# A change to a kernel

A Trainium2 kernel in raw Bass. Each change is traced through the code before it is run; then its result is given, and at the end why.

## The inputs

From the reference program:

~~~python
D_MODEL = 1024
BATCH = 1
SEQ = 1024
DEPTH = 1
NSA_HEADS = 8
NSA_KV_GROUPS = 2
NSA_HEAD_DIM = 64
NSA_WIDTH = NSA_HEADS * NSA_HEAD_DIM
NSA_KV_DIM = NSA_KV_GROUPS * NSA_HEAD_DIM
CMP_LEN = 32
CMP_STRIDE = 16
CMP_HIDDEN = 64
SEL_BLOCK = 64
SEL_TOPK = 16
WINDOW = 512
Q_BLOCK = 128
FORCE_BONUS = 1.0e4
MLSTM_HEADS = 4
MLSTM_HEAD_DIM = 128
MLSTM_WIDTH = MLSTM_HEADS * MLSTM_HEAD_DIM
MLSTM_CONV = 4
MLSTM_CHUNK = 64
IN_SIZES = (NSA_WIDTH, NSA_KV_DIM, NSA_KV_DIM, NSA_KV_DIM, NSA_KV_DIM, NSA_KV_DIM, NSA_KV_DIM, NSA_HEADS * 3,
            MLSTM_WIDTH, MLSTM_WIDTH, MLSTM_WIDTH, MLSTM_WIDTH, MLSTM_HEADS, MLSTM_HEADS)
D_IN = 3360
MIX_WIDTH = NSA_WIDTH + MLSTM_WIDTH
MEM_LEN = 256
MEM_HEADS = 4
MEM_HEAD_DIM = D_MODEL // MEM_HEADS
D_FF = 2816
FFN_CONV = 3
EPS = 1e-6
kernel_name = 'hymba_nsa_mlstm_convffn_block'
~~~

The reference program's inputs, by name, type and shape:

~~~text
x: float32 [1, 1024, 1024]
mem: float32 [1, 256, 1024]
g_mix: float32 [1, 1024]
w_in: float32 [1, 1024, 3360]
cmp_pos_k: float32 [1, 32, 64]
cmp_w1_k: float32 [1, 2048, 64]
cmp_w2_k: float32 [1, 64, 64]
cmp_pos_v: float32 [1, 32, 64]
cmp_w1_v: float32 [1, 2048, 64]
cmp_w2_v: float32 [1, 64, 64]
mlstm_conv_w: float32 [1, 4, 1024]
mlstm_b_i: float32 [1, 4]
mlstm_b_f: float32 [1, 4]
g_head_nsa: float32 [1, 512]
g_head_mlstm: float32 [1, 512]
w_out: float32 [1, 1024, 1024]
g_mem_q: float32 [1, 1024]
g_mem_kv: float32 [1, 1024]
w_mem_q: float32 [1, 1024, 1024]
w_mem_k: float32 [1, 1024, 1024]
w_mem_v: float32 [1, 1024, 1024]
w_mem_o: float32 [1, 1024, 1024]
g_ffn: float32 [1, 1024]
w_up: float32 [1, 1024, 5632]
ffn_conv_w: float32 [1, 3, 5632]
w_down: float32 [1, 2816, 1024]
g_final: float32 [1024]
~~~

## The kernel

This version passes the check below. Parts that the changes do not touch are left out, as marked.

~~~python
from contextlib import ExitStack, contextmanager
import concourse.bass as bass
from concourse import mybir
FP32 = mybir.dt.float32
FP32R = mybir.dt.float32r
ACT = mybir.ActivationFunctionType
ALU = mybir.AluOpType
AX = mybir.AxisListType
P = 128
D = 1024
SEQ = 1024
KT = D // P
TT = SEQ // P
HALF = 512
NH, G, DH = 8, 2, 64
CMP_LEN, CMP_STRIDE, CMP_HID = 32, 16, 64
NCMP = (SEQ - CMP_LEN) // CMP_STRIDE + 1
WT = 512 // P
MH, MDH, TAPS = 4, 128, 4
MEMT = 256 // P
MEM = 256
XH, XDH = 4, 256
FF = 2816
FT = FF // P
FTAPS = 3
EPS = 1e-6
NEG = -1e30
C_Q, C_KC, C_VC, C_KS, C_VS, C_KW, C_VW, C_GT = 0, 512, 640, 768, 896, 1024, 1152, 1280
C_MQ, C_MK, C_MV, C_MO, C_MI, C_MF = 1304, 1816, 2328, 2840, 3352, 3356
R_I, R_F = 32, 64
PARAM_LOADS = 18
JOB_ORDER = [(k % TT, k // TT) for k in range(2 * TT)]
FIRST_KV = 11 + 4 * MH + KT
TILES = FIRST_KV + 4 * KT + 3 * FT
JOBS = 2 * 2 * TT
def job_of(j):
    return (j // (2 * TT), *JOB_ORDER[j % (2 * TT)])
def comes_first(j):
    u, i, br = job_of(j)
    return JOB_ORDER.index((i, br)) < JOB_ORDER.index((i, 1 - br))
def has_second(j):
    _, i, br = job_of(j)
    return br == 1 or i >= 4
X_ORDER = [("s", 0), ("s", 1), ("s", 2), ("s", 3), ("t", 0), ("s", 4), ("s", 5), ("t", 2),
           ("s", 6), ("s", 7), ("t", 4), ("t", 6)]
JOBS_1 = sum(has_second(j) for j in range(JOBS))
class Tally:
    def __init__(self, sem, step=1):
        self.sem, self.step, self.n, self.loops = sem, step, 0, []
    def add(self, k=1):
        self.n += k
    def value(self, behind=0):
        v = (self.n - behind) * self.step
        assert v > 0
        for i, per in self.loops:
            v = i * (per * self.step) + v
        return v
    def past(self, k):
        return bool(self.loops) or self.n > k
    def next(self):
        self.n += 1
        return self.value()
    def up(self, k=1):
        self.n += k
        return self.step * k
@contextmanager
def engine_loop(eng, turns, per_turn):
    with eng.Fori(0, turns) as i:
        began = {t: t.n for t, _ in per_turn}
        for t, per in per_turn:
            t.loops.append((i, per))
        yield i
        off = [(t.sem, t.n - began[t], per) for t, per in per_turn if t.n - began[t] != per]
        assert not off, off
        for t, per in per_turn:
            t.loops.pop()
            t.n = began[t] + per * turns
def build(nc, x, mem, g_mix, w_in, cmp_pos_k, cmp_w1_k, cmp_w2_k, cmp_pos_v, cmp_w1_v, cmp_w2_v,
# ... lines 79 to 81 left out
    with ctx:
        KB = 1024
        BASE = 16 * KB + 128
        END = 229344
        def at(name, offset, shape, dt=FP32):
            size = 4
            for s in shape[1:]:
                size *= s
            assert BASE + offset + size <= END, (name, BASE + offset + size - END)
            return nc.alloc_sbuf_tensor_at(name, shape, dt, offset=BASE + offset)
        cursor = [0]
        def keep(name, shape, dt=FP32):
            size = 4
            for s in shape[1:]:
                size *= s
            t = at(name, cursor[0], shape, dt)
            cursor[0] += (size + 31) // 32 * 32
            return t
# ... lines 100 to 106 left out
        N_GAIN, N_CM, N_POS, N_CF = 6 * KT, TAPS * 2 * MH, 2 * CMP_LEN, FTAPS * 2 * FT
# ... lines 108 to 110 left out
        G_MIX, G_HEAD, G_MQ, G_MKV, G_FFN, G_FIN = range(6)
        conv_m = par[:, N_GAIN:N_GAIN + N_CM].rearrange("p (t k) -> p t k", t=TAPS)
        pos = par[:, N_GAIN + N_CM:N_GAIN + N_CM + N_POS].rearrange("p (a l) -> p a l", a=2)
        conv_f = par[:, N_GAIN + N_CM + N_POS:].rearrange("p (t k) -> p t k", t=FTAPS)
        PAR_TILES = [(N_GAIN + N_CM, 0), (N_POS, N_GAIN + N_CM), (2 * 2 * FT, N_GAIN + N_CM + N_POS),
                     (2 * FT, N_GAIN + N_CM + N_POS + 2 * 2 * FT)]
        bias_if = keep("bias_if", [MH, 2])
        gate_sig = keep("gate_sig", [P, TT, NH * 3])
        log_in = keep("log_in", [P, TT, MH])
        den_floor = keep("den_floor", [P, TT, MH])
        ssq = keep("ssq", [P, TT, NH + MH])
        rstd = keep("rstd", [P, TT, NH + MH])
        sums = keep("sums", [P, 8])
        shift = keep("shift", [P, 8])
        coef = keep("coef", [P, 8])
        fw = keep("fw", [P, 2, FTAPS])
        col = keep("col", [P, 4, TT])
        mmask = keep("mmask", [P, P])
        FREE = cursor[0]
        x_tok = at("x_tok", FREE, [P, TT, D])
        junk = at("junk", FREE + 32 * KB, [P, D])
        nq = at("nq", FREE, [P, NH // 2, SEQ])
        w1 = at("w1", FREE, [P, 2, CMP_LEN, CMP_HID])
        k_a = [at(f"k_a{br}", FREE + (16 + 16 * br) * KB, [P, G, SEQ], FP32R) for br in range(2)]
        k_b = [at(f"k_b{br}", FREE + (24 + 16 * br) * KB, [P, G, SEQ], FP32R) for br in range(2)]
        v_tok = at("v_tok", FREE + 48 * KB, [P, 2, TT, P])
        o_nsa = at("o_nsa", FREE + 56 * KB, [P, TT, NH * DH])
        g_rows = at("g_rows", FREE + 56 * KB, [NH * 3, SEQ])
        g_i = at("g_i", FREE + 60 * KB, [MH, SEQ])
        g_f = at("g_f", FREE + 64 * KB, [MH, SEQ])
        g_t = at("g_t", FREE + 68 * KB, [MH, SEQ])
        m_rows = at("m_rows", FREE + 72 * KB, [MH, SEQ])
        o = FREE + 76 * KB
        kc_a = at("kc_a", o, [P, G, DH], FP32R)
        kc_b = at("kc_b", o + 512, [P, G, DH], FP32R)
        vc = at("vc", o + 1024, [DH, G, DH])
        ident_r = at("ident_r", o + 1536, [P, P], FP32R)
        mask_diag = at("mask_diag", o + 2048, [P, P], FP32R)
        mask_edge = at("mask_edge", o + 2560, [P, P], FP32R)
        mask_cmp = at("mask_cmp", o + 3072, [P, TT, DH], FP32R)
        keep_cmp = at("keep_cmp", o + 5120, [P, 1])
        gate_h = at("gate_h", o + 5376, [P, 2, TT, 3])
        r = o + 5632
# ... lines 154 to 159 left out
        q_st = [at(f"q_st{u}", r + 4 * KB * u, [P, SEQ], FP32R) for u in range(2)]
# ... lines 161 to 207 left out
        ps = ctx.enter_context(nc.psum_tensor("ps", [P, 8, HALF], FP32))
        ps_flat = ps[:, :, :].rearrange("p b n -> p (b n)")
        names = {}
        for name in ("chunk_done chunk_freed tile_started weights_split w_loaded0 w_loaded1 w_hi_made gate_cols pool_chain "
# ... lines 212 to 218 left out
            names[name] = ctx.enter_context(nc.semaphore(name))
        for i in range(TT):
            names[f"x_loaded{i}"] = ctx.enter_context(nc.semaphore(f"x_loaded{i}"))
        class View:
            def __init__(self):
                self.t = {}
            def __call__(self, name, step=1):
                if name not in self.t:
                    self.t[name] = Tally(names[name], step)
                return self.t[name]
        whole = lambda m: m[tuple([slice(None)] * len(m.shape))]
        block = ctx.enter_context(nc.Block())
        rows = lambda g, s=1: slice(DH * g, DH * g + DH)
# ... lines 232 to 239 left out
            def load(weights, k_tiles=True):
                s = weights_split.n % 2
                weights_split.add(1)
                if weights_split.past(2):
                    sp.wait_ge(weights_split.sem, weights_split.value(2))
                if k_tiles:
                    sp.dma_start(w_raw[s][:, :].rearrange("p (k m) -> p k m", k=KT),
                                               weights.rearrange("(k p) m -> p k m", p=P)).then_inc(
                                                   loaded[s].sem, loaded[s].up())
                else:
                    sp.dma_start(w_raw[s][:, :], weights).then_inc(loaded[s].sem, loaded[s].up())
            def w_loop(turns, tiles):
                return engine_loop(sp, turns, [(weights_split, tiles), (loaded[0], tiles // 2), (loaded[1], tiles // 2)])
# ... lines 253 to 275 left out
            def load_all(weights):
                with w_loop(KT // 2, 2) as i:
                    for u in range(2):
                        load(weights[:, bass.ds(i * (2 * P) + u * P, P)])
# ... lines 280 to 346 left out
            def split_pairs(turns, with_high=True):
                per = [(loaded[0], 1), (loaded[1], 1), (weights_split, 2), (tile_started, 2),
                       (w_hi_made, 2) if with_high else (kv_hi_made, 2)]
                with engine_loop(pool, turns, per):
                    split_tile(1, with_high)
                    split_tile(0, with_high)
# ... lines 353 to 358 left out
        def _(pe):
# ... lines 360 to 373 left out
            def open_chunk():
                if chunk_done.n >= 4:
                    pe.wait_ge(chunk_freed.sem, chunk_done.value(3))
                return chunk_done.n % 4
            def freed_now():
                pe.wait_ge(chunk_freed.sem, chunk_done.value())
            def product(out_ap, slot_k, x_hi, x_lo, first, last, tag=None):
                whi, wlo = slot_k
                ins = mm(out_ap, whi, x_hi, start=first, stop=False)
                if tag:
                    ins.then_inc(tile_started.sem, tile_started.up())
                mm(out_ap, whi, x_lo, start=False, stop=False)
                return mm(out_ap, wlo, x_hi, start=False, stop=last)
            def next_weights():
                pe.wait_ge(weights_split.sem, weights_split.next())
                return (weights_split.n - 1) % 2
            def each_piece(c, k):
                pe.wait_ge(h_ready.sem, h_ready.next())
            def gemm_tile(x_hi, x_lo, width=SEQ, wait_piece=None):
                s = next_weights()
                for c in range(0, width, HALF):
                    n = min(HALF, width - c)
                    b = open_chunk()
                    for k in range(KT):
                        if wait_piece:
                            wait_piece(c // HALF, k)
                        w = (w_hi[s][:, k * P:k * P + P], w_lo[s][:, k * P:k * P + P])
                        last = product(ps[:, b, 0:n], w, x_hi[:, k, c:c + n], x_lo[:, k, c:c + n],
                                       k == 0, k == KT - 1, tag=(c == 0 and k == 0))
                    last.then_inc(chunk_done.sem, chunk_done.up())
            def gemm_loop(turns, tiles, x_hi, x_lo, width=SEQ):
                per = tiles * ((width + HALF - 1) // HALF)
                assert per % 4 == 0
                with engine_loop(pe, turns, [(weights_split, tiles), (tile_started, tiles), (chunk_done, per)]):
                    for _ in range(tiles):
                        gemm_tile(x_hi, x_lo, width)
            def transposes(parts):
                b = open_chunk()
                for src, n, at_col in parts:
                    m = src.shape[-1]
                    last = transpose(ps[0:m, b, at_col:at_col + n], src, ident[0:n, 0:n])
                last.then_inc(chunk_done.sem, chunk_done.up())
# ... lines 416 to 466 left out
            transposes([(g_rows[:, j * P:j * P + P], NH * 3, j * 32) for j in range(TT)])
            pe.wait_ge(log_rows_ready.sem, log_rows_ready.next())
            b = open_chunk()
            for src, at_col in ((g_i, 0), (g_f, 64)):
                for j in range(TT):
                    last = transpose(ps[:, b, at_col + MH * j:at_col + MH * j + MH], src[:, j * P:j * P + P],
                                     ident[0:MH, 0:MH])
            last.then_inc(chunk_done.sem, chunk_done.up())
            freed_now()
            with engine_loop(pe, G, [(scores_ready, 2 * JOBS), (q_ready, 4), (probs_ready, 2 * JOBS), (pt_made0, 2 * JOBS),
                                     (pt_made1, 2 * JOBS_1), (pt_copied0, 2 * JOBS), (pt_copied1, 2 * JOBS_1), (o_ready, 2 * JOBS),
                                     (o_taken, 2 * JOBS)]) as g:
                with engine_loop(pe, 2, [(scores_ready, JOBS), (q_ready, 2), (probs_ready, JOBS), (pt_made0, JOBS), (pt_made1, JOBS_1),
                                         (pt_copied0, JOBS), (pt_copied1, JOBS_1), (o_ready, JOBS), (o_taken, JOBS)]):
                    ga = pe.snap(g * SEQ)
                    gc = pe.snap(g * DH)
                    gv = gc
                    def moving(tensor, base, off, n):
                        return tensor[:, :, :].rearrange("p g s -> p (g s)")[:, bass.ds(base + off, n)]
                    def scores(j):
                        u, i, br = job_of(j)
                        if j % TT == 0 and j % (2 * TT) == 0:
                            pe.wait_ge(q_ready.sem, q_ready.next())
                        if j >= 2:
                            pe.wait_ge(probs_ready.sem, scores_ready.value(1))
                        first = 0 if br == 0 else max(0, i - WT)
                        n = (i - first + 1) * P
                        q = q_st[u][:, i * P:i * P + P]
                        bank = 2 * (j % 2)
                        for c in range(0, n, HALF):
                            m = min(HALF, n - c)
                            o = ps[:, bank + c // HALF, 0:m]
                            at_key = first * P + c
                            masks = []
                            if c <= n - P < c + HALF:
                                masks.append((n - P - c, mask_diag))
                            if br == 1 and i >= WT and c == 0:
                                masks.append((0, mask_edge))
                            mm(o, q, moving(k_a[br], ga, at_key, m), start=True, stop=False)
                            last = mm(o, q, moving(k_b[br], ga, at_key, m), start=False, stop=not masks)
                            for z, (a, mask) in enumerate(masks):
                                last = mm(ps[:, bank + c // HALF, a:a + P], ident_r[:, :], mask[:, :],
                                          start=False, stop=z == len(masks) - 1)
                        if br == 1:
                            o = ps[:, bank + 1, P:P + DH]
                            kc_ = lambda z: z[:, :, :].rearrange("p g s -> p (g s)")[:, bass.ds(gc, DH)]
                            mm(o, q, kc_(kc_a), start=True, stop=False)
                            mm(o, q, kc_(kc_b), start=False, stop=False)
                            last = mm(o, ident_r[:, :], mask_cmp[:, i, :], start=False, stop=True)
                        last.then_inc(scores_ready.sem, scores_ready.up())
# ... lines 517 to 590 left out
            def mixed_piece(c, k):
                if k == 0 and c == 0:
                    pe.wait_ge(chunk_freed.sem, chunk_done.value(8))
                if k >= 4:
                    pe.wait_ge(split_ready.sem, 2 * (k - 4) + c + 1)
# ... lines 596 to 603 left out
            def token_sums():
                sq_used.add(2 + KT)
                pe.wait_ge(sq_used.sem, sq_used.value())
                for j in range(TT):
                    last = mm(ps[:, 4, j:j + 1], acc[:, j * P:j * P + P], ones[:, :], start=True, stop=True)
                last.then_inc(sums_ready.sem, sums_ready.up())
            def spread(bank, column):
                for j in range(TT):
                    last = mm(ps[:, bank + j // 4, (j % 4) * P:(j % 4 + 1) * P], column(j).to_broadcast([P, P]),
                              ident[:, :], start=True, stop=True)
                last.then_inc(spread_ready.sem, spread_ready.up())
            def spread_roots():
                pe.wait_ge(r_col_ready.sem, r_col_ready.next())
                spread(6, lambda j: col[:, 0, j:j + 1])
# ... lines 618 to 639 left out
                def x_scores(i):
                    b = open_chunk()
                    for z in range(2):
                        last = mm(ps[:, b, 0:MEM], xq[:, z, i * P:i * P + P], xk_flat[:, bass.ds(keys + z * MEM, MEM)],
                                  start=z == 0, stop=z == 1)
                    last.then_inc(chunk_done.sem, chunk_done.up())
                    made[i] = chunk_done.n
                def x_turn(i):
                    pe.wait_ge(chunk_freed.sem, chunk_done.value(chunk_done.n - made[i + 1]))
                    b = open_chunk()
                    for j in range(MEMT):
                        for d in range(2):
                            last = transpose(ps[:, b, (2 * j + d) * P:(2 * j + d + 1) * P],
                                             xp[(i + d) % 4][:, j * P:j * P + P], ident[:, :])
                    last.then_inc(chunk_done.sem, chunk_done.up())
# ... lines 655 to 669 left out
            def down(b):
                s = next_weights()
                pe.wait_ge(z_ready.sem, z_ready.next())
                for m in range(KT):
                    for c in range(2):
                        bank = open_chunk()
                        w = (w_hi[s][:, m * P:m * P + P], w_lo[s][:, m * P:m * P + P])
                        product(ps[:, bank, :], w, z_hi[b][:, c * HALF:c * HALF + HALF],
                                         z_lo[b][:, c * HALF:c * HALF + HALF], True, True, tag=(m == 0 and c == 0)).then_inc(
                                             chunk_done.sem, chunk_done.up())
            gemm_tile(h_hi, h_lo, wait_piece=each_piece)
# ... lines 681 to 701 left out
        def _(act):
# ... lines 703 to 721 left out
            def chunk():
                b = chunk_done.n % 4
                act.wait_ge(chunk_done.sem, chunk_done.next())
                return b
            def load(dst, src):
                act.dma_start(dst, src).then_inc(params_loaded.sem, params_loaded.up())
# ... lines 728 to 744 left out
            def freed_now():
                act.wait_ge(chunk_freed.sem, chunk_done.value())
# ... lines 747 to 775 left out
            for br in range(2):
                for c in range(2):
                    b = chunk()
                    cs = slice(c * HALF, c * HALF + HALF)
                    for g in range(G):
                        f(k_a[br][rows(g), g, cs], ps[rows(g), b, :], ACT.Copy).then_inc(
                            khi_ready.sem, khi_ready.up())
                        f(k_b[br][rows(1 - g), g, cs], ps[rows(g), b, :], ACT.Copy).then_inc(
                            khi_ready.sem, khi_ready.up())
                chunk_done.add(2)
            act.wait_ge(f_abs_ready.sem, f_abs_ready.next())
            f(g_t[:, :], g_t[:, :], ACT.Exp).then_inc(ln_step.sem, ln_step.up())
            act.wait_ge(ln_step.sem, ln_step.value())
            f(g_t[:, :], g_t[:, :], ACT.Ln, bias=1.0).then_inc(ln_step.sem, ln_step.up())
            act.wait_ge(ln_step.sem, ln_step.value())
            chunk_done.add(2 + NH)
            chunk_done.add(4)
            chunk_done.add(1)
            freed_now()
            f(gate_sig[:, :, :], gate_sig[:, :, :], ACT.Sigmoid).then_inc(gates_ready.sem, gates_ready.up())
            chunk_done.add(1)
            freed_now()
            f(den_floor[:, :, :], den_floor[:, :, :], ACT.Exp, scale=-1.0).then_inc(floor_ready.sem, floor_ready.up())
            loop = lambda eng, n, k: engine_loop(eng, n, [(q_hi_ready, 2 * k), (probs_ready, k * JOBS), (shift_ready, k * JOBS),
                                                          (pt_made0, k * JOBS), (pt_made1, k * JOBS_1), (pt_copied1, k * JOBS_1),
                                                          (o_taken, k * JOBS), (o_stage_taken, 2 * k)])
            with loop(act, G, 2) as g:
                with loop(act, 2, 1) as hp:
                    nq_flat = nq[:, :, :].rearrange("p a s -> p (a s)")
                    at_q = act.snap((g * 2 + hp) * SEQ)
                    for u in range(2):
                        f(q_st[u][rows(u), :], nq_flat[rows(u), bass.ds(at_q, SEQ)], ACT.Copy).then_inc(
                            q_hi_ready.sem, q_hi_ready.up())
                    for st in range(JOBS + 3):
                        z = st - 2
                        if 0 <= z < JOBS:
                            u, i, br = job_of(z)
                            n = i + 1 if br == 0 else min(i, WT) + 1
                            pt_made0.add(1)
                            if has_second(z):
                                act.wait_ge(pt_made1.sem, pt_made1.next())
                                m = max(0, n - 4)
                                last = None
                                if m:
                                    last = f(probs_t[z % 2][:, 4:n, :], ps[:, 5, 0:m * P], ACT.Copy)
                                if br == 1:
                                    last = f(probs_t[z % 2][0:DH, TT - 1, :], ps[0:DH, 5, 3 * P:4 * P], ACT.Copy)
                                last.then_inc(pt_copied1.sem, pt_copied1.up())
                        if st < JOBS:
                            u, i, br = job_of(st)
                            n = (i + 1 if br == 0 else min(i, WT) + 1) * P
                            if st >= 3:
                                act.wait_ge(pt_made0.sem, pt_made0.value(1))
                                if any(has_second(a) for a in range(st - 2)):
                                    act.wait_ge(pt_made1.sem, pt_made1.value(int(has_second(st - 2))))
                            act.wait_ge(shift_ready.sem, shift_ready.next())
                            flat = ps_flat[:, 2 * (st % 2) * HALF:2 * (st % 2) * HALF + 2 * HALF]
# ... lines 833 to 843 left out
                    for u in range(2):
                        o_taken.add(JOBS // 2)
                        act.wait_ge(o_taken.sem, o_taken.value())
                        f(o_nsa[:, :, bass.ds(act.snap((g * 4 + hp * 2 + u) * DH), DH)],
                                       o_stage[:, u, :, :], ACT.Copy).then_inc(o_stage_taken.sem, o_stage_taken.up())
            act.wait_ge(ssq_ready.sem, ssq_ready.next())
            f(rstd[:, :, 0:NH], ssq[:, :, 0:NH], ACT.Sqrt, scale=1.0 / DH, bias=EPS).then_inc(
                std_ready.sem, std_ready.up())
            with engine_loop(act, MH, [(chunk_done, 32), (conv_ready, 2), (hi_ready, 2), (silu_done, 2),
                                       (diag_ready, 1), (decay_ready, 12), (hm_ready, 1),
                                       (hm_taken, 1), (gate_done, 1)]) as h:
                for hi, scale in ((mq_hi, MDH ** -0.5), (mk_hi, 1.0)):
                    act.wait_ge(conv_ready.sem, conv_ready.next())
                    f(u_conv[:, :], u_conv[:, :], ACT.Silu).then_inc(silu_done.sem, silu_done.up())
                    act.wait_ge(silu_done.sem, silu_done.value())
                    f(hi[:, :], u_conv[:, :], ACT.Copy, scale=scale).then_inc(hi_ready.sem, hi_ready.up())
                chunk_done.add(8 + 2 + 2)
                act.wait_ge(diag_ready.sem, diag_ready.next())
                f(u_conv[:, :], u_conv[:, :], ACT.Exp).then_inc(decay_ready.sem, decay_ready.up())
                for n, (j, a, e) in enumerate(pieces):
                    chunk_done.add(1)
                    a2 = a + P if a == P * j else a
                    if a2 < e:
                        if n >= 2:
                            act.wait_ge(chunk_freed.sem, chunk_done.value(2))
                        f(decay[n % 2][:, 0:e - a2], m_bc[:, a2:e], ACT.Exp, bias=head_a[:, 0, j:j + 1]).then_inc(
                            decay_ready.sem, decay_ready.up())
                f(o_gate[:, bass.ds(h, 1), :], o_gate[:, bass.ds(h, 1), :], ACT.Sigmoid).then_inc(
                    gate_done.sem, gate_done.up())
                chunk_done.add(8)
                act.wait_ge(hm_ready.sem, hm_ready.next())
                f(h_mls[:, :, bass.ds(act.snap(h * MDH), MDH)],
                                    u_conv[:, :].rearrange("p (t d) -> p t d", d=MDH), ACT.Copy).then_inc(
                                        hm_taken.sem, hm_taken.up())
            x_v = x[0, :, :].rearrange("(t p) d -> p t d", p=P)
# ... lines 879 to 881 left out
            act.wait_ge(ssq_ready.sem, ssq_ready.value())
            f(rstd[:, :, NH:NH + MH], ssq[:, :, NH:NH + MH], ACT.Sqrt, scale=1.0 / MDH, bias=EPS).then_inc(
                std_ready.sem, std_ready.up())
            for k in range(4):
# ... lines 886 to 889 left out
            for k in range(4, 8):
                for c in range(2):
                    chunk_done.add(1)
                    freed_now()
                    f(h_hi[:, k, c * HALF:c * HALF + HALF], gated[2 * (k % 2) + c][:, :], ACT.Copy).then_inc(
                        hi_ready.sem, hi_ready.up())
            act.wait_ge(chunk_done.sem, chunk_done.value())
# ... lines 897 to 899 left out
            def square(u, src):
                freed_now()
                act.wait_ge(sq_used.sem, sq_used.value(1))
                f(sq[u][:, :], src, ACT.Square).then_inc(sq_ready.sem, sq_ready.up())
                sq_used.add(1)
            def square_loop(turns=KT // 2):
                x_flat = x_t[:, :, :].rearrange("p k s -> p (k s)")
                with engine_loop(act, turns, [(chunk_done, 4), (sq_ready, 2), (sq_used, 2)]) as i:
                    for u in range(2):
                        chunk_done.add(2)
                        at_tile = act.snap(i * (2 * SEQ) + (KT - 2 * turns + u) * SEQ)
                        square(u, x_flat[:, bass.ds(at_tile, SEQ)])
            def norm_root():
                act.wait_ge(col_ready.sem, col_ready.next())
                f(col[:, 0, :], col[:, 0, :], ACT.Sqrt, scale=1.0 / D, bias=EPS).then_inc(
                    std_ready.sem, std_ready.up())
            def split_hi(src, n0, n1, gain=None):
                for n in range(n0, n1):
                    k, cs = n % KT, slice(n // KT * HALF, n // KT * HALF + HALF)
                    f(h_hi[:, k, cs], src[:, k, cs], ACT.Copy,
                      scale=1.0 if gain is None else gains[:, gain, k:k + 1]).then_inc(hi_ready.sem, hi_ready.up())
            act.wait_ge(mem_loaded.sem, mem_loaded.value())
            for i in range(MEMT):
# ... lines 923 to 933 left out
            for k in range(KT):
                b = chunk()
                f(hm_hi[:, k, :], ps[:, b, 0:MEM], ACT.Copy, scale=gains[:, G_MKV, k:k + 1]).then_inc(
                    hi_ready.sem, hi_ready.up())
            w_loaded = [w_loaded0, w_loaded1]
# ... lines 939 to 941 left out
            for n in range(2 * KT):
                slot = (FIRST_KV + n) % 2
                act.wait_ge(w_loaded[slot].sem, w_loaded[slot].next())
                act.wait_ge(tile_started.sem, tile_started.value())
                f(w_hi[slot][:, :], w_raw[slot][:, :], ACT.Copy).then_inc(kv_hi_made.sem, kv_hi_made.up())
                tile_started.add(1)
                if n == 0:
# ... lines 949 to 969 left out
            def first_tap(s):
                chunk_done.add(2)
                freed_now()
                f(fc[s][:, :], fu[s][:, 8:8 + SEQ], ACT.Copy, scale=fw[:, s, FTAPS - 1:FTAPS]).then_inc(
                    tap_ready.sem, tap_ready.up())
            def pair(b, downs):
                first_tap(0)
                act.wait_ge(conv_done.sem, conv_done.next())
                f(fg[:, :], fc[0][:, :], ACT.Gelu).then_inc(gelu_ready.sem, gelu_ready.up())
                if z_ready.past(0):
                    act.wait_ge(z_ready.sem, z_ready.value())
                first_tap(1)
                conv_done.add(1)
                chunk_done.add(16 * downs)
                act.wait_ge(z_made.sem, z_made.next())
                f(z_hi[b][:, :], fc[1][:, :], ACT.Copy).then_inc(hi_ready.sem, hi_ready.up())
                z_ready.add(1)
            pair(0, 0)
# ... lines 988 to 1001 left out
        def _(dve):
# ... lines 1003 to 1022 left out
            def chunk(k=1):
                assert chunk_freed.n == chunk_done.n
                b = chunk_done.n % 4
                chunk_done.add(k)
                dve.wait_ge(chunk_done.sem, chunk_done.value())
                return b
            def both(b):
                assert b % 2 == 0
                return ps_flat[:, b * HALF:b * HALF + SEQ]
            def wait_hi():
                dve.wait_ge(hi_ready.sem, hi_ready.next())
            def low(out_lo, src, hi, gain=None):
                if gain is None:
                    return tt(out_lo, src, hi.bitcast(FP32), ALU.subtract)
                return stt(out_lo, src, gain, hi.bitcast(FP32), ALU.mult, ALU.subtract)
# ... lines 1038 to 1079 left out
            for g in range(G):
                src = ps[0:DH, b, DH * g:DH * g + NCMP]
                dve.tensor_copy(kc_b[rows(1), g, 0:NCMP], src).then_inc(vector_chain.sem, vector_chain.up())
                dve.tensor_copy(kc_a[rows(0), g, 0:NCMP], src).then_inc(vector_chain.sem, vector_chain.up())
                dve.wait_ge(vector_chain.sem, vector_chain.value())
                low(kc_a[rows(1), g, 0:NCMP], src, kc_a[rows(0), g, 0:NCMP]).then_inc(
                    vector_chain.sem, vector_chain.up())
                last = low(kc_b[rows(0), g, 0:NCMP], src, kc_a[rows(0), g, 0:NCMP])
# ... lines 1088 to 1093 left out
            for br in range(2):
                for c in range(2):
                    b = chunk()
                    cs = slice(c * HALF, c * HALF + HALF)
                    for g in range(G):
                        khi_ready.add(2)
                        dve.wait_ge(khi_ready.sem, khi_ready.value())
                        low(k_a[br][rows(1 - g), g, cs], ps[rows(g), b, :], k_a[br][rows(g), g, cs]).then_inc(
                            vector_chain.sem, vector_chain.up())
                        last = low(k_b[br][rows(g), g, cs], ps[rows(g), b, :], k_a[br][rows(g), g, cs])
# ... lines 1104 to 1108 left out
            b = chunk(2)
            dve.tensor_copy(g_rows[:, :], ps_flat[0:NH * 3, b * HALF:b * HALF + SEQ]).then_inc(
                vector_chain.sem, vector_chain.up())
            dve.tensor_copy(g_i[:, :], ps_flat[R_I:R_I + MH, b * HALF:b * HALF + SEQ]).then_inc(
# ... lines 1113 to 1122 left out
            for k in range(4):
                b = chunk(2)
                ts(nq[:, k, :], both(b), DH ** -0.5, None, ALU.mult).then_inc(chunk_freed.sem, chunk_freed.up(2))
            ln_step.add(2)
            dve.wait_ge(ln_step.sem, ln_step.value())
# ... lines 1128 to 1142 left out
                    dve.tensor_copy(v_tok[:, br, 4 * q:4 * q + 4, :],
                                         ps[:, b, :].rearrange("p (t d) -> p t d", d=P)).then_inc(
                                             chunk_freed.sem, chunk_freed.up())
            b = chunk()
            dve.tensor_copy(gate_sig[:, :, :],
                                 ps[:, b, 0:TT * 32].rearrange("p (t h) -> p t h", h=32)[:, :, 0:NH * 3]).then_inc(
                                     chunk_freed.sem, chunk_freed.up())
            b = chunk()
            dve.tensor_copy(log_in[:, :, :], ps[:, b, 0:TT * MH].rearrange("p (t h) -> p t h", h=MH)).then_inc(
                o_stage_taken.sem, o_stage_taken.up())
            dve.tensor_copy(den_floor[:, :, :], ps[:, b, 64:64 + TT * MH].rearrange("p (t h) -> p t h", h=MH)).then_inc(
                chunk_freed.sem, chunk_freed.up())
            dve.wait_ge(gates_ready.sem, gates_ready.next())
            tt(gate_sig[:, 0, 0:NH * 3:3], gate_sig[:, 0, 0:NH * 3:3], keep_cmp[:, :].to_broadcast([P, NH]), ALU.mult).then_inc(
                vector_chain.sem, vector_chain.up())
            dve.wait_ge(vector_chain.sem, vector_chain.value())
            CH_B = 2 + 2 * JOBS + 2 * (JOBS // 2)
            loop = lambda n, k: engine_loop(dve, n, [(q_hi_ready, 2 * k), (q_ready, 2 * k), (probs_ready, k * JOBS),
                                                     (scores_ready, k * JOBS), (shift_ready, k * JOBS), (pt_made0, k * JOBS),
                                                     (pt_copied0, k * JOBS), (o_ready, k * JOBS), (o_taken, k * JOBS),
                                                     (o_stage_taken, 2 * k), (vector_chain, k * CH_B)])
            with loop(G, 2) as g:
                with loop(2, 1) as hp:
                    at_q = dve.snap((g * 2 + hp) * SEQ)
                    at_h = dve.snap((g * 2 + hp) * 6)
                    nq_flat = nq[:, :, :].rearrange("p a s -> p (a s)")
                    q_hi_ready.add(2)
                    dve.wait_ge(q_hi_ready.sem, q_hi_ready.value())
                    for u in range(2):
                        low(q_st[u][rows(1 - u), :], nq_flat[rows(u), bass.ds(at_q, SEQ)], q_st[u][rows(u), :]).then_inc(
                            q_ready.sem, q_ready.up())
                    for u in range(2):
                        dve.tensor_copy(gate_h[:, u, :, :], gate_sig[:, :, bass.ds(at_h + 3 * u, 3)]).then_inc(
                            vector_chain.sem, vector_chain.up())
                    for st in range(JOBS + 4):
                        if st < JOBS:
                            u, i, br = job_of(st)
                            n = (i + 1 if br == 0 else min(i, WT) + 1) * P
                            c0 = 2 * (st % 4)
                            flat = ps_flat[:, 2 * (st % 2) * HALF:2 * (st % 2) * HALF + 2 * HALF]
                            dve.wait_ge(scores_ready.sem, scores_ready.next())
                            if br == 0:
                                dve.tensor_reduce(shift[:, c0:c0 + 1], flat[:, 0:n], AX.X, ALU.max,
                                                                  negate=True).then_inc(
                                                                      shift_ready.sem, shift_ready.up())
                            else:
                                dve.tensor_reduce(shift[:, c0 + 1:c0 + 2], flat[:, 0:n], AX.X, ALU.max, negate=True).then_inc(
                                    vector_chain.sem, vector_chain.up())
                                dve.tensor_reduce(shift[:, c0:c0 + 1], flat[:, 5 * P:5 * P + DH], AX.X,
                                                                  ALU.max, negate=True).then_inc(
                                                                      shift_ready.sem, shift_ready.up())
                        z = st - 3
                        if 0 <= z < JOBS:
                            w = 1 + job_of(z)[2]
                            c0 = 2 * (z % 4)
                            dve.wait_ge(probs_ready.sem, probs_ready.next())
                            dve.reciprocal(coef[:, c0:c0 + w], sums[:, c0:c0 + w]).then_inc(
# ... lines 1200 to 1209 left out
                        if 0 <= z < JOBS:
# ... lines 1211 to 1214 left out
                            tt(coef[:, c0:c0 + w], coef[:, c0:c0 + w],
                               gate_h[:, u, i, 1:2] if br == 0 else gate_h[:, u, i, 0:3:2], ALU.mult).then_inc(
                                   vector_chain.sem, vector_chain.up())
                        z = st - 4
                        if 0 <= z < JOBS:
# ... lines 1220 to 1222 left out
                            if z == 0:
                                dve.wait_ge(o_stage_taken.sem, o_stage_taken.value())
                            dve.wait_ge(vector_chain.sem, vector_chain.value(1 if st - 3 < JOBS else 0))
                            dve.wait_ge(o_ready.sem, o_ready.next())
                            parts = [(o[:, 0:DH], coef[:, c0 + br:c0 + br + 1])]
# ... lines 1228 to 1249 left out
            dve.wait_ge(std_ready.sem, std_ready.value())
            dve.reciprocal(rstd[:, :, 0:NH], rstd[:, :, 0:NH]).then_inc(vector_chain.sem, vector_chain.up())
            dve.wait_ge(vector_chain.sem, vector_chain.value())
            for i in range(TT):
                tt(o_nsa[:, i, :].rearrange("p (h d) -> p h d", d=DH),
                   o_nsa[:, i, :].rearrange("p (h d) -> p h d", d=DH),
                   rstd[:, i, 0:NH, None].to_broadcast([P, NH, DH]), ALU.mult).then_inc(
                       vector_chain.sem, vector_chain.up())
            dve.memset(u_raw[:, 0:4], 0.0).then_inc(vector_chain.sem, vector_chain.up())
            dve.memset(mv_tok[:, :, MDH:MDH + 1], 1.0).then_inc(hm_taken.sem, hm_taken.up())
            CH_C = 38
            with engine_loop(dve, MH, [(chunk_done, 32), (chunk_freed, 32), (ssq_ready, 1), (vector_chain, CH_C), (conv_ready, 2), (hi_ready, 2),
                                       (qk_ready, 1), (pick_ready, 1), (diag_ready, 1),
                                       (decay_ready, 12), (hm_ready, 1), (hm_taken, 1)]) as h:
                dve.tensor_copy(head_w[:, 0, :], conv_m[:, :, bass.ds(h, 1)]).then_inc(
                    vector_chain.sem, vector_chain.up())
                dve.tensor_copy(head_w[:, 1, :], conv_m[:, :, bass.ds(dve.snap(h + MH), 1)]).then_inc(
                    vector_chain.sem, vector_chain.up())
                dve.tensor_copy(head_a[:, 0, :], log_in[:, :, bass.ds(h, 1)]).then_inc(
                    vector_chain.sem, vector_chain.up())
                dve.tensor_copy(head_a[:, 1, :], den_floor[:, :, bass.ds(h, 1)]).then_inc(
                    vector_chain.sem, vector_chain.up())
                ts(m_pick[:, :], ident[0:MH, bass.ds(h, 1)].to_broadcast([MH, P]), -1.0, None, ALU.mult).then_inc(
                    pick_ready.sem, pick_ready.up())
                dve.wait_ge(hm_taken.sem, hm_taken.value())
# ... lines 1275 to 1297 left out
                b = chunk(2)
                dve.tensor_copy(o_gate[:, bass.ds(h, 1), :], both(b)).then_inc(chunk_freed.sem, chunk_freed.up(2))
                b = chunk(2)
                dve.tensor_copy(m_bc[:, :], both(b)).then_inc(chunk_freed.sem, chunk_freed.up(2))
# ... lines 1302 to 1353 left out
                dve.wait_ge(vector_chain.sem, vector_chain.value())
                dve.tensor_copy(ssq[:, :, bass.ds(dve.snap(h + NH), 1)], head_d[:, 2, :, None]).then_inc(
                    ssq_ready.sem, ssq_ready.up())
                hm_taken.add(1)
            dve.wait_ge(hm_taken.sem, hm_taken.value())
            std_ready.add(1)
            dve.wait_ge(std_ready.sem, std_ready.value())
            dve.reciprocal(rstd[:, :, NH:NH + MH], rstd[:, :, NH:NH + MH]).then_inc(vector_chain.sem, vector_chain.up())
            dve.wait_ge(vector_chain.sem, vector_chain.value())
            for i in range(TT):
# ... lines 1364 to 1367 left out
            for k in range(4):
                for c in range(2):
                    b = chunk()
                    wait_hi()
                    cs = slice(c * HALF, c * HALF + HALF)
                    low(h_lo[:, k, cs], ps[:, b, :], h_hi[:, k, cs], gains[:, G_HEAD, k:k + 1]).then_inc(
                        chunk_freed.sem, chunk_freed.up())
            gate_done.add(MH)
            dve.wait_ge(gate_done.sem, gate_done.value())
            def gated_piece(n):
                k, c = 4 + n // 2, n % 2
                b = chunk()
                if n >= 4:
                    dve.wait_ge(split_ready.sem, n - 3)
                stt(gated[n % 4][:, :], ps[:, b, :], gains[:, G_HEAD, k:k + 1], o_gate[:, k - 4, c * HALF:c * HALF + HALF],
                    ALU.mult, ALU.mult).then_inc(chunk_freed.sem, chunk_freed.up())
            gated_piece(0)
            for n in range(8):
# ... lines 1386 to 1389 left out
                wait_hi()
                low(h_lo[:, k, c * HALF:c * HALF + HALF], gated[n % 4][:, :], h_hi[:, k, c * HALF:c * HALF + HALF]).then_inc(
                    split_ready.sem, split_ready.up())
            def clear_sums():
                for c in range(2):
                    dve.memset(acc[:, c * HALF:c * HALF + HALF], 0.0).then_inc(sq_used.sem, sq_used.up())
                    dve.wait_ge(sq_used.sem, sq_used.value())
            def add_square(u):
                dve.wait_ge(sq_ready.sem, sq_ready.next())
                dve.wait_ge(sq_used.sem, sq_used.value())
                tt(acc[:, :], acc[:, :], sq[u][:, :], ALU.add).then_inc(sq_used.sem, sq_used.up())
            def residual_loop(turns=KT // 2):
                with engine_loop(dve, turns, [(chunk_done, 4), (chunk_freed, 4), (sq_ready, 2), (sq_used, 2)]) as i:
                    x_flat = x_t[:, :, :].rearrange("p k s -> p (k s)")
                    for u in range(2):
                        b = chunk(2)
                        dst = x_flat[:, bass.ds(dve.snap(i * (2 * SEQ) + (KT - 2 * turns + u) * SEQ), SEQ)]
                        tt(dst, both(b), dst, ALU.add).then_inc(chunk_freed.sem, chunk_freed.up(2))
                    for u in range(2):
                        add_square(u)
                dve.wait_ge(chunk_freed.sem, chunk_freed.value())
            def columns_start():
                dve.wait_ge(sums_ready.sem, sums_ready.next())
                dve.tensor_copy(col[:, 0, :], ps[:, 4, 0:TT]).then_inc(col_ready.sem, col_ready.up())
            def columns_end():
                dve.wait_ge(std_ready.sem, std_ready.next())
                dve.reciprocal(col[:, 0, :], col[:, 0, :]).then_inc(r_col_ready.sem, r_col_ready.up())
            def copy_spread(dst, bank):
                dve.wait_ge(spread_ready.sem, spread_ready.next())
                dve.tensor_copy(dst, ps_flat[:, bank * HALF:bank * HALF + SEQ]).then_inc(
                    vector_chain.sem, vector_chain.up())
                dve.wait_ge(vector_chain.sem, vector_chain.value())
            def split_low(src, gain=None):
                for n in range(2 * KT):
                    k, cs = n % KT, slice(n // KT * HALF, n // KT * HALF + HALF)
                    wait_hi()
                    low(h_lo[:, k, cs], src[:, k, cs], h_hi[:, k, cs],
                        None if gain is None else gains[:, gain, k:k + 1]).then_inc(h_ready.sem, h_ready.up())
            dve.wait_ge(std_ready.sem, std_ready.next())
            dve.reciprocal(rstd[:, 0:MEMT, 0:1], rstd[:, 0:MEMT, 0:1]).then_inc(vector_chain.sem, vector_chain.up())
# ... lines 1430 to 1483 left out
                def finish():
                    i = waiting.pop(0)
                    dve.wait_ge(x_exp_ready.sem, x_exp_ready.next())
                    dve.reciprocal(sums[:, i % 4:i % 4 + 1], sums[:, i % 4:i % 4 + 1]).then_inc(
                        vector_chain.sem, vector_chain.up())
                    dve.wait_ge(vector_chain.sem, vector_chain.value())
                    ts(xp[i % 4][:, :], xp[i % 4][:, :], sums[:, i % 4:i % 4 + 1], None, ALU.mult).then_inc(
                        chunk_freed.sem, chunk_freed.up())
# ... lines 1492 to 1522 left out
            def scaled(s):
                b = chunk(2)
                tt(fu[s][:, 8:8 + SEQ], both(b), r_bc[:, :], ALU.mult).then_inc(chunk_freed.sem, chunk_freed.up(2))
            def taps(s):
                dve.wait_ge(tap_ready.sem, tap_ready.next())
                for k in range(1, FTAPS):
                    ins = stt(fc[s][:, :], fu[s][:, 8 - k:8 - k + SEQ], fw[:, s, FTAPS - 1 - k:FTAPS - k], fc[s][:, :],
                              ALU.mult, ALU.add)
                    if k < FTAPS - 1:
                        ins.then_inc(vector_chain.sem, vector_chain.up())
                        dve.wait_ge(vector_chain.sem, vector_chain.value())
                ins.then_inc(conv_done.sem, conv_done.up())
            def down_tiles():
                for m in range(KT):
                    b = chunk(2)
                    tt(x_t[:, m, :], both(b), x_t[:, m, :], ALU.add).then_inc(chunk_freed.sem, chunk_freed.up(2))
# ... lines 1539 to 1576 left out
_INS = ["x", "mem", "g_mix", "w_in", "cmp_pos_k", "cmp_w1_k", "cmp_w2_k", "cmp_pos_v", "cmp_w1_v", "cmp_w2_v",
        "mlstm_conv_w", "mlstm_b_i", "mlstm_b_f", "g_head_nsa", "g_head_mlstm", "w_out", "g_mem_q", "g_mem_kv",
        "w_mem_q", "w_mem_k", "w_mem_v", "w_mem_o", "g_ffn", "w_up", "ffn_conv_w", "w_down", "g_final"]
def kernel(**inputs):
# ... lines 1581 to 1585 left out
    for name in _INS:
        a = np.ascontiguousarray(inputs[name])
        arrays[f"in_{name}"] = a
        args.append(nc.dram_tensor(f"in_{name}", a.shape, mybir.dt.from_np(a.dtype), kind="ExternalInput").ap())
    args.append(nc.dram_tensor("out_y", (1, SEQ, D), FP32, kind="ExternalOutput").ap())
# ... lines 1591 to 1594 left out
~~~

## The check

Each version is built for the chip and then run in the instruction-level simulator with its race detector on. The run must end, and the outputs must be finite and agree with the reference within bounds. A version can fail by a data race, a semaphore race, a deadlock, NaN or inf, wrong values, a read of memory that it has not written, or a refusal by the build. The simulator fills memory that was never written with NaN and refuses most reads of bytes that still belong to an earlier tile.

## Change 1, to the kernel above

~~~diff
--- before.py
+++ after.py
@@ -29,6 +29,7 @@
 C_MQ, C_MK, C_MV, C_MO, C_MI, C_MF = 1304, 1816, 2328, 2840, 3352, 3356
 R_I, R_F = 32, 64
 PARAM_LOADS = 18
+Q_SPLITS = (2, 2 * TT + 3)
 JOB_ORDER = [(k % TT, k // TT) for k in range(2 * TT)]
 FIRST_KV = 11 + 4 * MH + KT
 TILES = FIRST_KV + 4 * KT + 3 * FT
@@ -485,7 +486,7 @@
                         return tensor[:, :, :].rearrange("p g s -> p (g s)")[:, bass.ds(base + off, n)]
                     def scores(j):
                         u, i, br = job_of(j)
-                        if j % TT == 0 and j % (2 * TT) == 0:
+                        if j % (2 * TT) == 0:
                             pe.wait_ge(q_ready.sem, q_ready.next())
                         if j >= 2:
                             pe.wait_ge(probs_ready.sem, scores_ready.value(1))
@@ -799,14 +800,17 @@
             loop = lambda eng, n, k: engine_loop(eng, n, [(q_hi_ready, 2 * k), (probs_ready, k * JOBS), (shift_ready, k * JOBS),
                                                           (pt_made0, k * JOBS), (pt_made1, k * JOBS_1), (pt_copied1, k * JOBS_1),
                                                           (o_taken, k * JOBS), (o_stage_taken, 2 * k)])
+            f(q_st[0][rows(0), :], nq[rows(0), 0, :], ACT.Copy).then_inc(q_hi_ready.sem, q_hi_ready.up())
             with loop(act, G, 2) as g:
                 with loop(act, 2, 1) as hp:
                     nq_flat = nq[:, :, :].rearrange("p a s -> p (a s)")
                     at_q = act.snap((g * 2 + hp) * SEQ)
-                    for u in range(2):
-                        f(q_st[u][rows(u), :], nq_flat[rows(u), bass.ds(at_q, SEQ)], ACT.Copy).then_inc(
-                            q_hi_ready.sem, q_hi_ready.up())
+                    at_next = act.snap((g * 2 + hp + 1) % (NH // 2) * SEQ)
                     for st in range(JOBS + 3):
+                        if st in Q_SPLITS:
+                            u, at_head = (1, at_q) if st == Q_SPLITS[0] else (0, at_next)
+                            f(q_st[u][rows(u), :], nq_flat[rows(u), bass.ds(at_head, SEQ)], ACT.Copy).then_inc(
+                                q_hi_ready.sem, q_hi_ready.up())
                         z = st - 2
                         if 0 <= z < JOBS:
                             u, i, br = job_of(z)
@@ -1161,20 +1165,23 @@
                                                      (scores_ready, k * JOBS), (shift_ready, k * JOBS), (pt_made0, k * JOBS),
                                                      (pt_copied0, k * JOBS), (o_ready, k * JOBS), (o_taken, k * JOBS),
                                                      (o_stage_taken, 2 * k), (vector_chain, k * CH_B)])
+            dve.wait_ge(q_hi_ready.sem, q_hi_ready.next())
+            low(q_st[0][rows(1), :], nq[rows(0), 0, :], q_st[0][rows(0), :]).then_inc(q_ready.sem, q_ready.up())
             with loop(G, 2) as g:
                 with loop(2, 1) as hp:
                     at_q = dve.snap((g * 2 + hp) * SEQ)
                     at_h = dve.snap((g * 2 + hp) * 6)
                     nq_flat = nq[:, :, :].rearrange("p a s -> p (a s)")
-                    q_hi_ready.add(2)
-                    dve.wait_ge(q_hi_ready.sem, q_hi_ready.value())
-                    for u in range(2):
-                        low(q_st[u][rows(1 - u), :], nq_flat[rows(u), bass.ds(at_q, SEQ)], q_st[u][rows(u), :]).then_inc(
-                            q_ready.sem, q_ready.up())
+                    at_next = dve.snap((g * 2 + hp + 1) % (NH // 2) * SEQ)
                     for u in range(2):
                         dve.tensor_copy(gate_h[:, u, :, :], gate_sig[:, :, bass.ds(at_h + 3 * u, 3)]).then_inc(
                             vector_chain.sem, vector_chain.up())
                     for st in range(JOBS + 4):
+                        if st - 1 in Q_SPLITS:
+                            u, at_head = (1, at_q) if st - 1 == Q_SPLITS[0] else (0, at_next)
+                            dve.wait_ge(q_hi_ready.sem, q_hi_ready.next())
+                            low(q_st[u][rows(1 - u), :], nq_flat[rows(u), bass.ds(at_head, SEQ)],
+                                q_st[u][rows(u), :]).then_inc(q_ready.sem, q_ready.up())
                         if st < JOBS:
                             u, i, br = job_of(st)
                             n = (i + 1 if br == 0 else min(i, WT) + 1) * P
~~~

### Trace

1. The diff, hunk by hunk.
- `Q_SPLITS = (2, 2 * TT + 3)` = (2, 19), a new constant.
- PE `scores`: the condition becomes `j % 16 == 0`; semaphore `q_ready`.
- ACT: one Copy into `q_st[0][0:64]` from `nq[0:64, 0, :]` before the loop; inside it, `q_st[1][64:128]` at st=2 (offset `at_q`) and `q_st[0][0:64]` at st=19 (new `at_next`); semaphore `q_hi_ready`.
- DVE: one `low` into `q_st[0][64:128]` before the loop; `q_st[1][0:64]` at st=3 and `q_st[0][64:128]` at st=20; semaphores `q_hi_ready`, `q_ready`. The turn-start wait for both copies is removed.

2. PE condition. `j % 16 == 0` implies `j % 8 == 0`, so the two conditions are equal. JOBS = 32; jobs 0..15 have u=0, jobs 16..31 have u=1. In pair turn t = 2g+hp (0..3), PE waits `q_ready >= 2t+1` at j=0 and `>= 2t+2` at j=16.

3. Counts. `Tally.value` is i·per + n. The instruction before the loop leaves n=1 on both engines, and `engine_loop` measures from `began`; each body adds 2, so the assert `t.n - began[t] != per` stays quiet.
- ACT increments `q_hi_ready`: 1 before the loop, 2t+2 at st=2, 2t+3 at st=19; the last is 9.
- DVE waits: 1, then 2t+2 at st=3, 2t+3 at st=20. Turn 0: 2, 3. Turn 1: 4, 5. Turn 3: 4·1+2·1+2 = 8, then 9. They match.
- `q_ready`: increment 2t+1 is q_st[0] for turn t (before the loop for t=0, else st=20 of turn t−1); 2t+2 is q_st[1]. These are the values PE waits for. Increment 9 has no waiter among the printed lines.

4. Data. `at_next` = (t+1) % 4 · 1024: 1024, 2048, 3072, 0, all inside the 4096 columns of `nq_flat`. Without the modulo the last would be 4096; with it the final copy is a repeat of pair 0 that no score reads. The pre-loop source `nq[rows(0), 0, :]` equals offset 0. `%` on a loop index is a new expression form for `snap`; the Trainium skill does not say whether it is accepted, and one extra register per engine is used. This stays a build risk only. Operands, dtypes and partition ranges of the copies and `low` are those of the removed lines: both SBUF inputs of `low` start on `rows(u)`, the same quadrant.

5. First use: is `nq` written before the pre-loop copy? DVE writes it with `ts(nq[:, k, :], ...).then_inc(chunk_freed.sem, ...)`; ACT runs `freed_now()` twice afterwards, before the Sigmoid and the Exp, with counts beyond those chunks. The new copy stands directly after the Exp, where the first turn's copy stood, so earlier users of the bytes at `r` are covered by the same waits. The pre-loop `low` waits `q_hi_ready >= 1`. Both are ordered.

6. Does ACT's st=19 write of `q_st[0][0:64]` overtake PE's reads in `scores(0..15)`? ACT's last waits come from st=18: `act.wait_ge(shift_ready.sem, shift_ready.next())`, job 18 of the turn. DVE increments it after `dve.wait_ge(scores_ready.sem, scores_ready.next())` for job 18, and the Trainium skill, page "PSUM — Partial Sum Buffer", states that matmuls start and complete in program order. So `scores(15)` is complete. DVE's st=20 write of `q_st[0][64:128]` has itself waited on `scores_ready` for job 19. PE's reads are behind both writes.

7. Does that same ACT write overtake DVE's earlier read of `q_st[0][rows(0)]` in `low`? That `low` increments `q_ready` to 2t+1, PE waits on it before `scores(0)`, and `scores_ready` → `shift_ready` leads on to ACT. The chain runs on completions. It also orders DVE's two successive writes of `q_st[0][64:128]`, since DVE waits on `scores_ready`.

8. Does ACT's st=2 write of `q_st[1][64:128]` overtake the previous turn's `scores(16..31)`? ACT waited on `shift_ready` for job 31 at st=31 of that turn and for job 1 of this turn. The previous `low` on q_st[1] gave `q_ready` 2t, awaited by `scores(16)` of that turn. DVE's st=3 write follows its `scores_ready` wait for job 2. In turn 0 the write only comes later than before. PE's read at j=16 waits 2t+2, which follows DVE's wait on `q_hi_ready` 2t+2, so both halves are in place.

9. Deadlock? DVE st=3 needs ACT at the start of st=2. ACT's st=0 and 1 need shifts 0 and 1, issued by DVE at st=0 and 1; at the turn start ACT needs `o_taken` of the previous turn, all issued by DVE before its new turn. DVE st=20 needs ACT through st=18: shift 18 (DVE st=18), `pt_made1` for job 16 and `pt_made0`, made by PE after `probs_ready` for job 16 and DVE copies. PE's `turn` and `values` order is left out. The st=3 case has DVE wait for ACT at st−1, as st=20 does, while DVE at st=19 has only waited for probs 16. Apart from shift 18, ACT's st=18 can need at most PE work on job 16, and the printed ACT waits put it before probs 18, which DVE's st=21 needs; DVE's copy offsets are left out. PE `scores(16)` needs DVE st=3 and the next `scores(0)` needs st=20, both far earlier. No cycle shows in the printed lines.

10. Semaphore races. Increment 2t+3 of `q_hi_ready` comes at ACT st=19, after shift 18, which DVE issues after passing its wait for 2t+2. Increment 2t+4 follows shift 1 of the next turn, after DVE's st=20 wait. `q_ready` 2t+2 follows `scores_ready` for job 2, so PE has passed its wait for 2t+1; 2t+3 follows job 19, past the wait at j=16. Each wait has one increment that meets it.

11. Removed waits. The turn-start `dve.wait_ge(q_hi_ready...)` also placed DVE's `gate_h` copies after ACT's turn start, hence after `o_taken` for all 32 jobs. Are the `gate_h` writes still behind the last read `tt(coef, coef, gate_h[:, u, i, ...])` at st=34? That `tt` increments `vector_chain`, and at st=35 (z=31) DVE runs `dve.wait_ge(vector_chain.sem, vector_chain.value(1 if st - 3 < JOBS else 0))`; 32 < 32 is false, so it waits for the full count, the `tt` included. The hazard is closed on DVE itself. `o_stage` keeps its own wait `o_stage_taken` at z=0. `shift` column 0, rewritten at st=0, was read by ACT in job 28, whose `probs_ready` DVE awaited at st=31. PE's `scores(0)` and `scores(1)` have no `probs_ready` wait, and `q_ready` 2t+1 now arrives at st=20 of the previous turn, so it no longer holds them behind jobs 30 and 31, which use banks 0..3. The cover is PE's own later work: ACT's `pt_made` for jobs 30 and 31 come from transposes of the probabilities, and PE's tally lists `probs_ready` at JOBS per turn, so those waits precede the next turn. Those lines are left out.

12. After the loop. The spare writes at st=19 and st=20 of turn 3 touch `q_st[0]` and read `nq`. DVE awaits the ACT copy with `q_hi_ready` 9. The spare `low` increments only `q_ready` 9, which nobody awaits, and later phases may reuse the bytes at `r` or `FREE`; those layouts are left out. Eleven more jobs of DVE work follow it, with `vector_chain` waits on later instructions, and the same page calls the VectorE queue strict FIFO; no printed line shows a conflicting writer.

13. Weighing. No certain fault appears. Counts, offsets and waits agree on all four turns. The riskiest new access is ACT's st=19 overwrite of `q_st[0][0:64]`, closed by `act.wait_ge(shift_ready.sem, shift_ready.next())` at st=18. Lesser risks are the unawaited spare `low`, the bank reuse at the turn start and the `%` in `snap`. The forecast is a pass.

Verdict before the run: it passes the check (chance of passing: 77 in 100).

### Result

The version passed the check.

## Why change 1 passed

A near version read memory that it had not written, or went out of bounds:

~~~text
RuntimeError: Attempt to read data for sbuf tensor nq_75 (id: 32) accessed memory that's potentially conflicting with
  - k_a0_77 (line 92, 
~~~

From that version to this one:

~~~diff
--- before.py
+++ after.py
@@ -131,5 +131,5 @@
         x_tok = at("x_tok", FREE, [P, TT, D])
         junk = at("junk", FREE + 32 * KB, [P, D])
-        nq = at("nq", FREE, [P, NH // 2 + 1, SEQ])
+        nq = at("nq", FREE, [P, NH // 2, SEQ])
         w1 = at("w1", FREE, [P, 2, CMP_LEN, CMP_HID])
         k_a = [at(f"k_a{br}", FREE + (16 + 16 * br) * KB, [P, G, SEQ], FP32R) for br in range(2)]
@@ -806,5 +806,5 @@
                     nq_flat = nq[:, :, :].rearrange("p a s -> p (a s)")
                     at_q = act.snap((g * 2 + hp) * SEQ)
-                    at_next = act.snap((g * 2 + hp + 1) * SEQ)
+                    at_next = act.snap((g * 2 + hp + 1) % (NH // 2) * SEQ)
                     for st in range(JOBS + 3):
                         if st in Q_SPLITS:
@@ -1173,5 +1173,5 @@
                     at_h = dve.snap((g * 2 + hp) * 6)
                     nq_flat = nq[:, :, :].rearrange("p a s -> p (a s)")
-                    at_next = dve.snap((g * 2 + hp + 1) * SEQ)
+                    at_next = dve.snap((g * 2 + hp + 1) % (NH // 2) * SEQ)
                     for u in range(2):
                         dve.tensor_copy(gate_h[:, u, :, :], gate_sig[:, :, bass.ds(at_h + 3 * u, 3)]).then_inc(
~~~

The weak point was the prefetch at st=19 on ACT and st=20 on DVE. It fetches the next pair's query, and the last turn (g=1, hp=1) has no next pair. `at_next = act.snap((g * 2 + hp + 1) % (NH // 2) * SEQ)` and its DVE twin give 1024, 2048, 3072, 0. Every read therefore stays in the four slots that `ts(nq[:, k, :], ...)` writes for k in `range(4)`. The last copy repeats pair 0, and no printed score reads it.

The near version had no modulo and sized `nq` as `[P, NH // 2 + 1, SEQ]`. Its last offset was 4096 fp32 elements, bytes `FREE` + 16 KB to + 20 KB. `k_a0` starts at `FREE + 16 * KB`, and the key copies write it; no printed line writes slot 4 under the name `nq`. The message names that pair, `nq_75` against `k_a0_77`, but no instruction. The first reader is likely ACT's st=19 Copy, since the DVE `low` waits on its `q_hi_ready`. The rule is the check's: it refuses most reads of bytes that still belong to another tensor. Harm on the chip from that unused read: not run.

The overwrite of `q_st[0]` stays behind `scores(15)` through `act.wait_ge(shift_ready.sem, shift_ready.next())` at st=18.

The trace in hindsight. Step 4 decided the point that the near version failed on: offsets 1024, 2048, 3072, 0, and 4096 without the modulo. It did not tie 4096 to `k_a0`. Steps 3 and 6 to 8 closed the counts and overwrites. These details of the trace are false, and none changes its verdict. Step 9 has ACT's st=18 need `pt_made1` for job 16, but `job_of(16)` is (1, 0, 0), so `has_second` is False and the printed `pt_made0` and `pt_made1` waits there reach only job 15. Step 12 counts eleven more jobs after the spare `low`; it stands before job 20's reduction at st=20, so jobs 20 to 31, twelve, follow it. The last sentence of step 6 words the order backwards: PE's reads come before both writes, as its argument shows. Steps 9, 11 and 12 rested on left-out lines: `turn`, `values`, PE's `probs_ready` waits, and the layouts at `r`. The result settles, for the build and the simulator, that `%` inside `snap` is accepted, that no deadlock occurs, and that neither the bank reuse at the turn start nor the spare `low` is flagged as a race.

To carry over. When a loop body is changed to prefetch the next turn's operand, compute the offset on the last turn and check which tensor last wrote those bytes. Enlarging a hand-placed tensor to cover the extra slot can lay it over its neighbour.
